# A change to a kernel

A Trainium2 kernel in Tile for eight cores. Each change is traced through the code before it is run; then its result is given, and at the end why.

## The inputs

From the reference program:

~~~python
D_MODEL = 1024
BATCH = 1
SEQ = 1024
DEPTH = 1
CHUNK = 64
MIX_W = D_MODEL
FOX_W = MIX_W // 2
LRU_W = MIX_W - FOX_W
FOX_HEADS = 8
FOX_HD = FOX_W // FOX_HEADS
LRU_BLOCKS = 8
LRU_BW = LRU_W // LRU_BLOCKS
LRU_C = 8.0
CONV_K = 4
D_FF = 4 * D_MODEL
Q_BLOCK = 128
LN_EPS = 1e-5
DN_ALPHA = (2.0 * DEPTH) ** 0.25
DN_BETA = (8.0 * DEPTH) ** -0.25
Q_OFF = 0
K_OFF = Q_OFF + FOX_W
V_OFF = K_OFF + FOX_W
LX_OFF = V_OFF + FOX_W
LG_OFF = LX_OFF + LRU_W
FG_OFF = LG_OFF + LRU_W
IN_COLS = FG_OFF + FOX_HEADS
kernel_name = "fox_rglru_macaron_deepnorm_block"
_drawn_inputs = setup_float32
def setup_float32(seed: int = 0) -> dict:
    key = jax.random.key(0)
    ks = iter(jax.random.split(key, 32))
    f32 = jnp.float32
    def nrm(shape, scale):
        return jax.random.normal(next(ks), shape, f32) * scale
    d_in, d_ff = D_MODEL ** -0.5, D_FF ** -0.5
    x = jax.random.normal(next(ks), (BATCH, SEQ, D_MODEL), f32)
    w_in = nrm((DEPTH, D_MODEL, IN_COLS), d_in)
    w_in = w_in.at[:, :, V_OFF:V_OFF + FOX_W].multiply(DN_BETA)
    a0 = jax.random.uniform(next(ks), (DEPTH, LRU_W), f32, 0.9, 0.999)
    p = a0 ** (1.0 / LRU_C)
    lru_lambda = jnp.log(p) - jnp.log1p(-p)
    return {
        "x": x,
        "ffn1_w_gate": nrm((DEPTH, D_MODEL, D_FF), d_in),
        "ffn1_w_up": nrm((DEPTH, D_MODEL, D_FF), d_in),
        "ffn1_w_down": nrm((DEPTH, D_FF, D_MODEL), d_ff * DN_BETA),
        "ln1_g": 1.0 + nrm((DEPTH, D_MODEL), 0.02),
        "ln1_b": nrm((DEPTH, D_MODEL), 0.02),
        "w_in": w_in,
        "b_forget": 3.0 + nrm((DEPTH, FOX_HEADS), 0.1),
        "conv_w": nrm((DEPTH, CONV_K, LRU_W), CONV_K ** -0.5),
        "conv_b": nrm((DEPTH, LRU_W), 0.02),
        "rg_wa": nrm((DEPTH, LRU_BLOCKS, LRU_BW, LRU_BW), LRU_BW ** -0.5),
        "rg_ba": nrm((DEPTH, LRU_BLOCKS, LRU_BW), 0.02),
        "rg_wx": nrm((DEPTH, LRU_BLOCKS, LRU_BW, LRU_BW), LRU_BW ** -0.5),
        "rg_bx": nrm((DEPTH, LRU_BLOCKS, LRU_BW), 0.02),
        "lru_lambda": lru_lambda,
        "w_out": nrm((DEPTH, MIX_W, D_MODEL), (MIX_W ** -0.5) * DN_BETA),
        "ln2_g": 1.0 + nrm((DEPTH, D_MODEL), 0.02),
        "ln2_b": nrm((DEPTH, D_MODEL), 0.02),
        "ffn2_w_gate": nrm((DEPTH, D_MODEL, D_FF), d_in),
        "ffn2_w_up": nrm((DEPTH, D_MODEL, D_FF), d_in),
        "ffn2_w_down": nrm((DEPTH, D_FF, D_MODEL), d_ff * DN_BETA),
        "ln3_g": 1.0 + nrm((DEPTH, D_MODEL), 0.02),
        "ln3_b": nrm((DEPTH, D_MODEL), 0.02),
    }
def setup_float32(seed=0):
    import zlib
    import numpy as np
    out = dict(_drawn_inputs(seed))
    spreads = {}
    factors = {'ln1_g': 2.671,
     'b_forget': 64.0,
     'rg_ba': 30.05,
     'rg_bx': 28.697,
     'ln2_g': 2.831,
     'ln2_b': 2.847,
     'ln3_g': 7.538,
     'ln3_b': 7.769}
    for name, (base, spread) in spreads.items():
        noise = np.random.default_rng([zlib.crc32(name.encode()), seed]).standard_normal(out[name].shape)
        drawn = base * np.exp(spread * noise) if base else spread * noise
        out[name] = __import__('jax').numpy.asarray(drawn.astype(out[name].dtype))
    for name, factor in factors.items():
        out[name] = (out[name] * factor).astype(out[name].dtype)
    return out
def setup_inputs():
    return {k: jnp.asarray(v).astype(jnp.bfloat16) for k, v in setup_float32(0).items()}
~~~

## The kernel

This version passes the check below.

~~~python
from concourse import mybir, bass, libnrt
import concourse.tile as tile
from concourse.kernels.custom_comms.operand import DstId, remote_transfer
BF = mybir.dt.bfloat16
F32 = mybir.dt.float32
AF = mybir.ActivationFunctionType
ALU = mybir.AluOpType
AX = mybir.AxisListType
POOL = mybir.EngineType.Pool
SYNC = mybir.DependencyInfo(mybir.DependencyClass.Sync, mybir.DependencyReason.DATA)
ALPHA = 2.0 ** 0.25
EPS = 1e-5
NEG = -1e30
SLOT = 322
def input_shard_spec():
    head = ("hbm", "core_a", "core_b")
    return {
        "ffn1_w_gate": (None, None, "hbm"),
        "ffn1_w_up": (None, None, "hbm"),
        "ffn1_w_down": (None, "hbm", None),
        "ffn2_w_gate": (None, None, "hbm"),
        "ffn2_w_up": (None, None, "hbm"),
        "ffn2_w_down": (None, "hbm", None),
        "b_forget": (None, "hbm"),
        "conv_w": (None, None, head),
        "conv_b": (None, head),
        "rg_wa": (None, head, None, None),
        "rg_ba": (None, head, None),
        "rg_wx": (None, head, None, None),
        "rg_bx": (None, head, None),
        "lru_lambda": (None, head),
    }
def core_of(arm, rank):
    dst = arm.logical - arm.logical % 8 + rank
    ph = libnrt.logical_to_physical_core_id(dst, node_id_4=arm.node_id_4, trn_type="TRN2")
    pa = libnrt.PhysicalAddress.from_phys(ph, node_id=arm.node_id_4)
    return pa, libnrt.get_dma_mask_from_physical(int(arm) % 128, ph)
def engines_from(arm, rank):
    src = arm.logical - arm.logical % 8 + rank
    ph = libnrt.logical_to_physical_core_id(src, node_id_4=arm.node_id_4, trn_type="TRN2")
    return bin(libnrt.get_dma_mask_from_physical(ph, int(arm) % 128)).count("1")
def pair_send(tc, cc, sem, dst, src):
    for arm in tc.SwitchCoreId([POOL], n=128):
        pa, mask = core_of(arm, (arm.logical % 8) ^ 1)
        cc.remote_dma(dst, src, remote_sem=sem, pid=pa.pnc, routing_id=pa.rid, dma_engine_mask=mask)
    cc.wait_inc(sem, 16, acquire=[dst])
def group_send(tc, cc, sem, dst, src):
    for arm in tc.SwitchCoreId([POOL], n=128):
        me = arm.logical % 8
        a, h = me >> 1, me & 1
        dests = []
        for b in range(4):
            pa, mask = core_of(arm, 2 * b + h)
            dests.append((bin(mask).count("1"), b, pa, mask))
        dests.sort(key=lambda t: (t[0], t[1]))
        used, transfers = 0, []
        for _, b, pa, mask in dests:
            take = 0
            for e in range(16):
                if mask >> e & 1 and not used >> e & 1 and bin(take).count("1") < 4:
                    take |= 1 << e
            assert bin(take).count("1") == 4
            used |= take
            transfers.append(
                remote_transfer(
                    dst_ids=[DstId(rid=pa.rid, pnc=pa.pnc)],
                    dma_engine_mask=take,
                    remote_sem=sem.sem,
                    src=src[:, b, :],
                    dst=dst[:, a, :],
                )
            )
        cc.remote_dma_fused(transfers)
    cc.wait_inc(sem, 16, acquire=[dst])
def kernel(tc, ins, outs):
    nc = tc.nc
    V, S, G, T = nc.vector, nc.scalar, nc.gpsimd, nc.tensor
    with (
        tc.sbuf_pool(name="const", bufs=1) as cp,
        tc.sbuf_pool(name="wts", bufs=13) as wp,
        tc.sbuf_pool(name="keep", bufs=1) as kp,
        tc.sbuf_pool(name="tmp", bufs=1) as tp,
        tc.psum_pool(name="pf", bufs=3) as pf,
        tc.psum_pool(name="py", bufs=2) as py,
        tc.psum_pool(name="pm", bufs=3) as pm,
    ):
        queue = []
        def load(out, in_, paced=True):
            ins = nc.sync.dma_start(out=out, in_=in_)
            if paced and len(queue) > 1:
                tc.add_manual_dep(ins.ins, queue[-2].ins.name, SYNC, reason="few loads ahead of an exchange")
            queue.append(ins)
        def load_gate_up(n):
            gu = []
            for c in range(4):
                pair = []
                for nm in ("gate", "up"):
                    d = ins[f"ffn{n}_w_{nm}"][0].rearrange("(k p) c -> p k c", p=128)
                    pair.append((wp.tile([128, 8, 512], BF, name=f"w{nm}{n}{c}", tag="w"), d))
                for lo in (0, 256):
                    for t, d in pair:
                        for k in (0, 4) if n == 2 else (0,):
                            e = k + 4 if n == 2 else 8
                            load(t[:, k:e, lo : lo + 256], d[:, k:e, c * 512 + lo : c * 512 + lo + 256], n == 2)
                        if n == 1 and not pids:
                            pids.append(nc.sync.partition_id())
                            load_x(0)
                if n == 1 and c == 0:
                    load_x(1)
                gu.append([t for t, _ in pair])
            return gu
        def load_down(n):
            d = ins[f"ffn{n}_w_down"][0].rearrange("(k p) c -> p k c", p=128)
            dn = []
            for col in range(2):
                for kh in range(2):
                    t = wp.tile([128, 8, 512], BF, name=f"wd{n}{col}{kh}", tag="w")
                    step = 2 if n == 2 else 4
                    for lo in range(0, 8, step):
                        load(t[:, lo : lo + step, :],
                             d[:, 8 * kh + lo : 8 * kh + lo + step, col * 512 : (col + 1) * 512], n == 2 or col > 0)
                    dn.append(t)
            return dn
        xs, pids = [], []
        def load_x(half):
            xr = kp.tile([128, 1024], BF, name=f"x{half}", tag=f"x{half}")
            load(xr[:], ins["x"][0][bass.ds((pids[0] // 2) * 128 + 512 * half, 128), :], False)
            xs.append(xr)
        loading = tc.manual_schedule(engines={mybir.EngineType.SP})
        loading.__enter__()
        w1 = (load_gate_up(1), load_down(1))
        wi = [wp.tile([128, 8, 2, 256], BF, name=f"wi{p}", tag="w") for p in range(2)]
        wv = cp.tile([128, 8, 260], BF, name="wv")
        w_in = ins["w_in"][0].rearrange("(k p) c -> p k c", p=128)
        hs = pids[0] % 2
        for k in (0, 4):
            load(wv[:, k : k + 4, 0:256], w_in[:, k : k + 4, bass.ds(hs * 256 + 1024, 256)])
        load(wv[:, :, 256:260], w_in[:, :, bass.ds(hs * 4 + 2560, 4)])
        for j, off in enumerate((0, 512, 1536, 2048)):
            for k in (0, 4):
                load(wi[j // 2][:, k : k + 4, j % 2, :], w_in[:, k : k + 4, bass.ds(hs * 256 + off, 256)])
        lnrow = {}
        def norm_rows(i):
            for c in "gb":
                nm = f"ln{i}_{c}"
                lnrow[nm] = cp.tile([128, 1024], BF, name=f"row_{nm}", tag=f"row{i % 2}{c}")
                load(lnrow[nm][:], ins[nm][0:1, :].to_broadcast([128, 1024]))
        norm_rows(1)
        wo = wp.tile([128, 4, 1024], BF, name="wo", tag="w")
        w_out = ins["w_out"][0]
        for lo, off in ((0, 0), (64, 512)):
            for c in (0, 512):
                load(wo[lo : lo + 64, :, c : c + 512],
                     w_out[bass.ds(hs * 256 + off, 256), c : c + 512].rearrange("(s p) c -> p s c", p=64))
        norm_rows(2)
        w2 = (load_gate_up(2), load_down(2))
        loading.__exit__(None, None, None)
        warm = cp.tile([128, 128], BF, name="warm")
        V.memset(warm[:], 0.0)
        ident = cp.tile([128, 128], BF, name="ident")
        nident = cp.tile([128, 128], BF, name="nident")
        maskq = cp.tile([128, 128], BF, name="maskq")
        maskk = cp.tile([128, 128], BF, name="maskk")
        tri = cp.tile([128, 128], F32, name="tri")
        last = cp.tile([128, 128], F32, name="last")
        hident = cp.tile([128, 128], BF, name="hident")
        for t, val in ((ident, 1.0), (nident, -1.0), (hident, 0.5)):
            V.memset(t[:], val)
            G.affine_select(out=t[:], in_=t[:], pattern=[[-1, 128]], compare_op=ALU.is_equal,
                            fill=0.0, base=0, channel_multiplier=1)
        V.memset(maskq[:], 0.0)
        G.affine_select(out=maskq[:], in_=maskq[:], pattern=[[-1, 128]], compare_op=ALU.is_ge,
                        fill=NEG, base=0, channel_multiplier=1)
        V.memset(maskk[:], 0.0)
        G.affine_select(out=maskk[:], in_=maskk[:], pattern=[[1, 128]], compare_op=ALU.is_ge,
                        fill=NEG, base=0, channel_multiplier=-1)
        V.memset(tri[:], -1.0)
        G.affine_select(out=tri[:], in_=tri[:], pattern=[[1, 128]], compare_op=ALU.is_ge,
                        fill=0.0, base=0, channel_multiplier=-1)
        V.memset(last[:], 1.0)
        G.affine_select(out=last[:], in_=last[:], pattern=[[0, 128]], compare_op=ALU.is_ge,
                        fill=0.0, base=-127, channel_multiplier=1)
        vec = cp.tile([40, 128], BF, name="vec")
        V.memset(vec[:], 0.0)
        for i, nm in enumerate(("ln1_g", "ln1_b", "ln2_g", "ln2_b")):
            nc.gpsimd.dma_start(out=vec[8 * i : 8 * i + 8, :], in_=ins[nm][0].rearrange("(k p) -> k p", p=128))
        for lo in (0, 64):
            nc.gpsimd.dma_start(out=vec[32:36, lo : lo + 64], in_=ins["conv_w"][0])
            nc.gpsimd.dma_start(out=vec[36:37, lo : lo + 64], in_=ins["conv_b"][:, :])
            nc.gpsimd.dma_start(out=vec[38:39, lo : lo + 64], in_=ins["lru_lambda"][:, :])
        nc.gpsimd.dma_start(out=vec[37:38, 0:64], in_=ins["rg_ba"][0])
        nc.gpsimd.dma_start(out=vec[37:38, 64:128], in_=ins["rg_bx"][0])
        wax = cp.tile([128, 128], BF, name="wax")
        nc.gpsimd.dma_start(out=wax[64:128, 0:64], in_=ins["rg_wa"][0, 0])
        nc.gpsimd.dma_start(out=wax[64:128, 64:128], in_=ins["rg_wx"][0, 0])
        bfor = cp.tile([128, 4], BF, name="bfor")
        nc.gpsimd.dma_start(out=bfor[:], in_=ins["b_forget"][0:1, :].to_broadcast([128, 4]))
        vecT = cp.tile([128, 40], F32, name="vecT")
        taps = cp.tile([128, 4, 64], BF, name="taps")
        hbias = cp.tile([128, 1], F32, name="hbias")
        csp = cp.tile([128, 2], F32, name="csp")
        lng = {1: vecT[:, 0:8], 2: vecT[:, 16:24]}
        lnb = {1: vecT[:, 8:16], 2: vecT[:, 24:32]}
        def vectors():
            vps = pm.tile([128, 40], BF, name="vps", tag="m")
            T.transpose(vps[:, :], vec[:, :], ident[0:40, 0:40])
            V.tensor_copy(vecT[:], vps[:, :])
            V.tensor_scalar(out=hbias[:], in0=vecT[:, 37:38], scalar1=0.5, scalar2=0.0, op0=ALU.mult, op1=ALU.add)
            S.activation(out=csp[:, 0:1], in_=vecT[:, 38:39], func=AF.Softplus, scale=-1.0)
            table(AF.Tanh)
            for i, m in ((1, -8.0), (0, -4.0)):
                V.tensor_scalar(out=csp[:, i : i + 1], in0=csp[:, 0:1], scalar1=m, scalar2=0.0,
                                op0=ALU.mult, op1=ALU.add)
            for i in range(4):
                V.tensor_scalar(out=taps[64:128, i, :], in0=ident[64:128, 64:128],
                                scalar1=vecT[64:128, 32 + i : 33 + i], scalar2=0.0, op0=ALU.mult, op1=ALU.add)
        def two(shape, dt, name):
            return [kp.tile(shape, dt, name=f"{name}{i}") for i in range(2)]
        rf1, rwo = (two([128, 1024], BF, n) for n in ("rf1", "rwo"))
        rf2 = rf1
        rz = two([128, 4, SLOT], BF, "rz")
        rc = two([128, 4, 2], BF, "rc")
        rm = two([128, 4, 128], BF, "rm")
        ka = kp.tile([128, 1024], BF, name="ka")
        qa = two([128, 512], BF, "qa")
        V.memset(ka[64:128, :], 0.0)
        V.memset(ka[96:97, :], 1.0)
        for t in qa:
            V.memset(t[64:128, :], 0.0)
            V.memset(t[64:67, :], 1.0)
        lxp = kp.tile([128, 3 + 1024], BF, name="lxp")
        V.memset(lxp[64:128, 0:3], 0.0)
        carry = two([128, 5], F32, "carry")
        V.memset(carry[0][:, 0:1], 0.0)
        hcarry = two([128, 1], F32, "hcarry")
        V.memset(hcarry[0][64:128, :], 0.0)
        halves = cp.tile([128, 1], F32, name="halves")
        V.memset(halves[:], -0.5)
        spare = cp.tile([1, 2], F32, name="spare")
        V.memset(spare[:], 0.25)
        ones4 = cp.tile([128, 4], F32, name="ones4")
        V.memset(ones4[:], 1.0)
        def to_columns(src, dst, g=None, b=None):
            p = [pm.tile([128, 4, 128], BF, name="tps", tag="m") for _ in range(2)]
            for k in range(8):
                T.transpose(p[k // 4][:, k % 4, :], src[:, k * 128 : (k + 1) * 128], ident[:])
            if g is None:
                V.tensor_copy(dst[:, 0:4, :], p[0][:])
                S.copy(dst[:, 4:8, :], p[1][:])
            else:
                for k in range(4):
                    V.tensor_scalar(out=dst[:, k, :], in0=p[0][:, k, :], scalar1=g[:, k : k + 1],
                                    scalar2=b[:, k : k + 1], op0=ALU.mult, op1=ALU.add)
                    S.activation(out=dst[:, k + 4, :], in_=p[1][:, k, :], func=AF.Identity,
                                 scale=g[:, k + 4 : k + 5], bias=b[:, k + 4 : k + 5])
        def table(func):
            S.activation(out=spare[:, 1:2], in_=spare[:, 0:1], func=func)
        def gate_up(w, xT, hT, landed):
            def evacuate(i, ps):
                th = tp.tile([128, 256], F32, name="th", tag="th", bufs=3)
                S.activation(out=th[:], in_=ps[:, 0, :], func=AF.Tanh, scale=0.5)
                V.scalar_tensor_tensor(out=th[:], in0=th[:], scalar=1.0, in1=ps[:, 0, :],
                                       op0=ALU.add, op1=ALU.mult)
                V.scalar_tensor_tensor(out=hT[:, i * 256 : (i + 1) * 256], in0=th[:], scalar=0.25 / ALPHA,
                                       in1=ps[:, 1, :], op0=ALU.mult, op1=ALU.mult)
            waiting = []
            for i in range(8):
                c, bp = divmod(i, 2)
                ps = pf.tile([128, 2, 256], F32, name="ps", tag="f")
                for j in range(2):
                    for b in range(2):
                        blk = 2 * bp + b
                        for k in range(8):
                            T.matmul(ps[:, j, b * 128 : (b + 1) * 128],
                                     w[0][c][j][:, k, blk * 128 : (blk + 1) * 128], xT[:, k, :],
                                     start=k == 0, stop=k == 7)
                    if j == 0:
                        while len(waiting) > (1 if held else 0):
                            evacuate(*waiting.pop(0))
                    yield 1.06, 0, landed(2 * i + j + 1)
                waiting.append((i, ps))
            for one in waiting:
                evacuate(*one)
        def down(w, hT, landed, col, out):
            y = py.tile([128, 512], F32, name="y", tag="y")
            for kb in range(16):
                T.matmul(y[:], hT[:, kb * 128 : (kb + 1) * 128], w[1][2 * col + kb // 8][:, kb % 8, :],
                         start=kb == 0, stop=False)
                if kb % 4 == 3 and kb < 15:
                    yield 1.05, 0, landed(16 + 4 * col + kb // 4 + 1)
            out.append(y)
        def reduce_pair(half, name, cc, sems, column, recv, resid, out):
            while holder:
                yield 0, 0.2, 0
            holder.append(recv)
            snd = tp.tile([128, 1024], BF, name="snd", tag="snd", bufs=2)
            st = tp.tile([128, 2, 6], F32, name="st", tag="st", bufs=2)
            s = tp.tile([128, 1024], F32, name="s", tag="s", bufs=2)
            ys = []
            for n in range(2):
                yield from column(n, ys)
                r = slice(n * 512, (n + 1) * 512)
                T.matmul(ys[n][:], hident[:], resid[:, r], start=False, stop=True)
                S.copy(snd[:, r], ys[n][:])
                pair_send(tc, cc, sems[n], recv[:, r], snd[:, r])
                if n == 0:
                    yield 1.3, 0, 0
            held.append(1)
            marks[half].add(name + " sent")
            yield 1.3, 2.4, 0
            for n in range(2):
                r = slice(n * 512, (n + 1) * 512)
                V.tensor_tensor(out=s[:, r], in0=ys[n][:], in1=recv[:, r], op=ALU.add)
                V.bn_stats(out=st[:, n, :], in_=s[:, r])
            holder.clear()
            mv = tp.tile([128, 2], F32, name="mv", tag="mv", bufs=2)
            V.bn_aggr(out=mv[:], in_=st[:])
            rs = tp.tile([128, 3], F32, name="rs", tag="rs", bufs=2)
            V.tensor_scalar(out=rs[:, 2:3], in0=mv[:, 1:2], scalar1=EPS / ALPHA**2, scalar2=0.0,
                            op0=ALU.add, op1=ALU.add)
            G.tensor_tensor(out=rs[:, 0:1], in0=rs[:, 2:3], in1=halves[:, 0:1], op=ALU.pow)
            V.scalar_tensor_tensor(out=rs[:, 1:2], in0=mv[:, 0:1], scalar=-1.0, in1=rs[:, 0:1],
                                   op0=ALU.mult, op1=ALU.mult)
            xn = tp.tile([128, 1024], BF, name="xn", tag="xn", bufs=2)
            V.tensor_scalar(out=xn[:, 0:640], in0=s[:, 0:640], scalar1=mv[:, 0:1], scalar2=rs[:, 0:1],
                            op0=ALU.subtract, op1=ALU.mult)
            S.activation(out=xn[:, 640:1024], in_=s[:, 640:1024], func=AF.Identity, scale=rs[:, 0:1], bias=rs[:, 1:2])
            out.append(xn)
            marks[half].add(name + " rows")
            yield 0, 4.2, 0
        def layer_norm_mid(i, xn, half, out):
            xT = kp.tile([128, 8, 128], BF, name=f"xT{i}{half}", tag=f"xT{half}")
            to_columns(xn, xT, lng[i], lnb[i])
            def rows():
                ax = kp.tile([128, 1024], BF, name=f"ax{i}{half}", tag=f"ax{half}")
                G.tensor_tensor(out=ax[:], in0=xn[:], in1=lnrow[f"ln{i}_g"][:], op=ALU.mult)
                G.tensor_tensor(out=ax[:], in0=ax[:], in1=lnrow[f"ln{i}_b"][:], op=ALU.add)
                return ax
            out.extend((xT, rows))
            held.clear()
            yield 0.6, 1.3, 0
        def mix_in(cc, half, sems, xT):
            zs = kp.tile([128, 4, SLOT], BF, name=f"zs{half}", tag="zs")
            cs_ = tp.tile([128, 4, 2], BF, name="cs_", tag="cs_", bufs=2)
            G.memset(zs[:, :, 320:322], 1.0)
            vf = pm.tile([128, 260], F32, name="vf", tag="m")
            for k in range(8):
                T.matmul(vf[:], xT[:, k, :], wv[:, k, :], start=k == 0, stop=k == 7)
            f = tp.tile([128, 12], F32, name="f", tag="f", bufs=2)
            V.tensor_tensor(out=f[:, 0:4], in0=vf[:, 256:260], in1=bfor[:], op=ALU.add)
            S.activation(out=f[:, 8:12], in_=f[:, 0:4], func=AF.Softplus, scale=-1.0)
            table(AF.Tanh)
            V.tensor_copy(zs[:, :, 256:320], vf[:, 0:256].rearrange("p (s c) -> p s c", s=4))
            yield 1.1, 0, 0
            for part in range(2):
                zp = []
                for w in range(2):
                    z = pm.tile([128, 2, 128], F32, name="zp", tag="m")
                    for j in range(2):
                        for k in range(8):
                            T.matmul(z[:, j, :], wi[part][:, k, w, j * 128 : (j + 1) * 128],
                                     xT[:, k, :], start=k == 0, stop=k == 7)
                    zp.append(z)
                    if part == 0 and w == 0:
                        cs = pm.tile([128, 4], F32, name="cs", tag="m")
                        T.matmul(cs[:], tri[:], f[:, 8:12], start=True, stop=True)
                        V.tensor_copy(cs_[:].bitcast(F32), cs[:].unsqueeze(2))
                        group_send(tc, cc, sems[0], rc[half][:], cs_[:])
                lo = 64 * part
                for odd in range(2):
                    dst = zs[lo : lo + 64, odd:4:2, :]
                    if part == 0:
                        S.mul(dst[:, :, 0:128], zp[0][64 * odd : 64 * odd + 64], 0.125)
                    else:
                        S.copy(dst[:, :, 0:128], zp[0][64 * odd : 64 * odd + 64])
                    V.tensor_copy(dst[:, :, 128:256], zp[1][64 * odd : 64 * odd + 64])
                if part == 0:
                    yield 2.2, 0, 0
            group_send(tc, cc, sems[1], rz[half][:], zs[:])
            marks[half].add("z sent")
            yield 2.2, 2.2, 0
        def forget_sums(half):
            c = rc[half][:].bitcast(F32)
            own = tp.tile([128, 4, 1], F32, name="c", tag="c", bufs=2)
            V.tensor_copy(own[:], c)
            tot = pm.tile([128, 4], F32, name="tot", tag="m")
            T.matmul(tot[:], last[:], own[:, :, 0], start=True, stop=True)
            V.tensor_tensor_scan(out=carry[half][:, 1:5], data0=ones4[:], data1=tot[:], initial=carry[half][:, 0:1],
                                 op0=ALU.mult, op1=ALU.add)
            if half == 0:
                V.tensor_copy(carry[1][:, 0:1], carry[0][:, 4:5])
            neg = tp.tile([128, 4], F32, name="neg", tag="neg", bufs=2)
            V.scalar_tensor_tensor(out=neg[:], in0=carry[half][:, 0:4], scalar=-1.0, in1=own[:, :, 0],
                                   op0=ALU.mult, op1=ALU.subtract)
            t3 = tp.tile([128, 4, 3], BF, name="t3", tag="t3", bufs=2)
            V.tensor_copy(t3[:, :, 0], neg[:])
            V.tensor_tensor(out=neg[:], in0=neg[:], in1=t3[:, :, 0], op=ALU.subtract)
            V.tensor_copy(t3[:, :, 1], neg[:])
            V.tensor_tensor(out=t3[:, :, 2], in0=neg[:], in1=t3[:, :, 1], op=ALU.subtract)
            yield 0, 1.4, 0
            rows = pm.tile([128, 512], F32, name="rows", tag="m")
            for b in range(4):
                T.matmul(rows[64:67, b * 128 : (b + 1) * 128], t3[:, b, :], ident[:], start=True, stop=True)
            S.copy(ka[64:67, half * 512 : half * 512 + 512], rows[64:67, :])
            yield 0.3, 0.5, 0
        def heads(half, mix):
            yield from forget_sums(half)
            r, q = rz[half], qa[half]
            k0 = t0 = half * 512
            P = slice(64, 128)
            def t(name, dt=F32):
                return tp.tile([128, 512], dt, name=name, tag=name)
            V.tensor_copy(q[0:64, :].rearrange("p (s c) -> p s c", s=4), r[0:64, :, 0:128])
            V.tensor_copy(ka[0:64, k0 : k0 + 512].rearrange("p (s c) -> p s c", s=4), r[0:64, :, 128:256])
            V.tensor_copy(lxp[P, 3 + t0 : 3 + t0 + 512].rearrange("p (s c) -> p s c", s=4), r[P, :, 0:128])
            lg = r[P, :, 128:256]
            g = t("g")
            g4 = g[P, :].rearrange("p (s c) -> p s c", s=4)
            S.activation(out=g4, in_=lg, func=AF.Square)
            G.tensor_scalar(out=g[P, :], in0=g[P, :], scalar1=0.044715, scalar2=1.0, op0=ALU.mult, op1=ALU.add)
            G.tensor_tensor(out=g4, in0=g4, in1=lg, op=ALU.mult)
            yield 0, 1.0, 0
            mx = tp.tile([128, 8], F32, name="mx", tag="mx", bufs=2)
            mb = tp.tile([128, 4], BF, name="mb", tag="mb", bufs=2)
            u = th = a = b = None
            for i in range(4):
                for ch in range(half + 1):
                    sp = pm.tile([128, 512], F32, name="sp", tag="m")
                    n = 512 if ch < half else i * 128
                    lhs = q[0:67, i * 128 : (i + 1) * 128]
                    if n:
                        T.matmul(sp[:, 0:n], lhs, ka[0:67, ch * 512 : ch * 512 + n], start=True, stop=True)
                    if ch == half:
                        d = slice(n, n + 128)
                        T.matmul(sp[:, d], lhs, ka[0:67, k0 + n : k0 + n + 128], start=True, stop=False)
                        T.matmul(sp[:, d], ident[:], maskq[:], start=False, stop=True)
                        n += 128
                    V.reduce_max(out=mx[:, 2 * i + ch : 2 * i + ch + 1], in_=sp[:, 0:n], axis=AX.X)
                if half:
                    V.tensor_tensor(out=mx[:, 2 * i : 2 * i + 1], in0=mx[:, 2 * i : 2 * i + 1],
                                    in1=mx[:, 2 * i + 1 : 2 * i + 2], op=ALU.max)
                if half and i:
                    yield 0.6, 0.8, 0
                if i == 0:
                    cu = pm.tile([128, 512], F32, name="cu", tag="m")
                    for j in range(4):
                        T.matmul(cu[P, :], taps[P, j, :], lxp[P, t0 + j : t0 + j + 512], start=j == 0, stop=j == 3)
                    u = t("u", BF)
                    S.activation(out=u[P, :], in_=cu[P, :], func=AF.Identity, bias=vecT[P, 36:37])
                elif i == 1:
                    gp = pm.tile([128, 512], F32, name="gp", tag="m")
                    T.matmul(gp[:], wax[P, :], u[P, :], start=True, stop=True)
                    th = t("gth")
                    S.activation(out=th[:], in_=gp[:], func=AF.Tanh, scale=0.5, bias=hbias[:])
                    a = t("a")
                    b = t("b")
                    S.activation(out=b[P, :], in_=th[0:64, :], func=AF.Exp, scale=csp[0:64, 1:2], bias=csp[0:64, 1:2])
                    V.tensor_scalar(out=b[P, :], in0=b[P, :], scalar1=-1.0, scalar2=-1.0, op0=ALU.mult, op1=ALU.max)
                    S.activation(out=a[P, :], in_=th[0:64, :], func=AF.Exp, scale=csp[0:64, 0:1], bias=csp[0:64, 0:1])
                    S.activation(out=g[P, :], in_=g[P, :], func=AF.Tanh, scale=0.7978845608028654)
                elif i == 2:
                    S.activation(out=b[P, :], in_=b[P, :], func=AF.Sqrt, bias=1.0)
                    table(AF.Exp)
                    G.tensor_scalar(out=g[P, :], in0=g[P, :], scalar1=1.0, scalar2=0.5, op0=ALU.add, op1=ALU.mult)
                    G.tensor_tensor(out=g4, in0=g4, in1=lg, op=ALU.mult)
                    V.scalar_tensor_tensor(out=th[P, :], in0=th[P, :], scalar=1.0, in1=u[P, :],
                                           op0=ALU.add, op1=ALU.mult)
            V.tensor_copy(mb[:], mx[:, 0:8:2])
            yield 2.0 + half, 2.0 + 2.5 * half, 0
            mr = pm.tile([128, 512], F32, name="mr", tag="m")
            for i in range(4):
                T.matmul(mr[96:97, i * 128 : (i + 1) * 128], mb[:, i : i + 1], nident[:], start=True, stop=True)
            S.copy(q[96:97, :], mr[96:97, :])
            V.scalar_tensor_tensor(out=b[P, :], in0=b[P, :], scalar=0.5, in1=th[P, :], op0=ALU.mult, op1=ALU.mult)
            V.tensor_tensor_scan(out=b[P, :], data0=a[P, :], data1=b[P, :], initial=hcarry[half][P, 0:1],
                                 op0=ALU.mult, op1=ALU.add)
            if half == 0:
                V.tensor_copy(hcarry[1][P, :], b[P, 511:512])
            V.scalar_tensor_tensor(out=mix[P, :, :], in0=g4, scalar=1.0 / ALPHA,
                                   in1=b[P, :].rearrange("p (s c) -> p s c", s=4), op0=ALU.mult, op1=ALU.mult)
            yield 0.2, 0.8, 0
            pts = []
            for j in range(4 * half + 4):
                jj = j - 4 * half
                q0 = max(0, jj) * 128
                sp = pm.tile([128, 512], F32, name="sp", tag="m")
                lhs = ka[0:97, j * 128 : (j + 1) * 128]
                if jj >= 0:
                    T.matmul(sp[:, q0 : q0 + 128], lhs, q[0:97, q0 : q0 + 128], start=True, stop=False)
                    T.matmul(sp[:, q0 : q0 + 128], ident[:], maskk[:], start=False, stop=True)
                    if q0 + 128 < 512:
                        T.matmul(sp[:, q0 + 128 : 512], lhs, q[0:97, q0 + 128 : 512], start=True, stop=True)
                else:
                    T.matmul(sp[:, :], lhs, q[0:97, :], start=True, stop=True)
                pt = tp.tile([128, 512], BF, name="pt", tag="pt", bufs=8)
                S.activation(out=pt[:, q0:512], in_=sp[:, q0:512], func=AF.Exp)
                pts.append(pt)
                if j % 2:
                    yield 0.6, 0.4, 0
            o = pm.tile([128, 4, 65], F32, name="o", tag="m")
            for i in range(4):
                n = 4 * half + i + 1
                for j in range(n):
                    T.matmul(o[:, i, :], pts[j][:, i * 128 : (i + 1) * 128],
                             rz[j // 4][:, j % 4, 256:321], start=j == 0, stop=j == n - 1)
            rcp = tp.tile([128, 4], F32, name="rcp", tag="rcp", bufs=2)
            V.reciprocal(out=rcp[:], in_=o[:, :, 64])
            on = tp.tile([128, 4, 64], BF, name="on", tag="on", bufs=2)
            V.scalar_tensor_tensor(out=on[:], in0=o[:, :, 0:64], scalar=1.0 / ALPHA,
                                   in1=rcp[:].unsqueeze(2).to_broadcast([128, 4, 64]), op0=ALU.mult, op1=ALU.mult)
            yield 0.5 + half, 0.9, 0
            ot = pm.tile([64, 4, 128], BF, name="ot", tag="m")
            for i in range(4):
                T.transpose(ot[:, i, :], on[:, i, :], ident[:])
            V.tensor_copy(mix[0:64, :, :], ot[:])
            yield 0.3, 0, 0
        def mix_out(half, n, out):
            y = py.tile([128, 512], F32, name="yo", tag="y")
            for s in range(4):
                T.matmul(y[:], rm[half][:, s, :], wo[:, s, n * 512 : (n + 1) * 512], start=s == 0, stop=False)
            out.append(y)
            yield from ()
        def finish(cc, sems, half, xn):
            ob = kp.tile([128, 1024], BF, name=f"ob{half}", tag=f"x{half}")
            width = 1024 // len(sems)
            for n, sem in enumerate(sems):
                r = slice(n * width, (n + 1) * width)
                V.tensor_tensor(out=ob[:, r], in0=xn[:, r], in1=lnrow["ln3_g"][:, r], op=ALU.mult)
                V.tensor_tensor(out=ob[:, r], in0=ob[:, r], in1=lnrow["ln3_b"][:, r], op=ALU.add)
                for arm in tc.SwitchCoreId([POOL], n=128):
                    me = arm.logical % 8
                    a, hh = me >> 1, me & 1
                    rows = slice(64 * hh, 64 * hh + 64)
                    pa, mask = core_of(arm, 0)
                    cc.remote_dma(fin[half][rows, a, r], ob[rows, r], remote_sem=sem,
                                  pid=pa.pnc, routing_id=pa.rid, dma_engine_mask=mask)
                    if me == 0:
                        cc.wait_inc(sem, sum(engines_from(arm, k) for k in range(8)), acquire=[fin[half][:, :, r]])
                nc.sync.dma_start(
                    out=outs[0][0][512 * half : 512 * half + 512, r].rearrange("(a p) d -> p a d", p=128),
                    in_=fin[half][:, :, r],
                )
        fin = []
        holder = []
        held = []
        mixs = two([128, 4, 128], BF, "mixs")
        stack = []
        def exchange(sems, bufs):
            if stack:
                stack.pop().__exit__(None, None, None)
            block = tc.collective(replica_groups=[list(range(8))], shared_outs=[t[:] for t in bufs], sems=sems)
            cc = block.__enter__()
            stack.append(block)
            return cc
        cc1 = exchange(6, (rf1[0], rf1[1], rc[0], rz[0]))
        later = {}
        def second():
            if "2" not in later:
                later["2"] = exchange(8, (rm[0], rwo[0], rc[1], rz[1], rm[1], rwo[1]))
            return later["2"]
        def third():
            if "3" not in later:
                later["3"] = exchange(7, (rf2[0], rf2[1], fin[0], fin[1]))
            return later["3"]
        def landed1(i):
            return 15.2 + 1.6 * i - 1.0
        def landed2(i):
            return 70 + 2.0 * i
        marks = [set(), set()]
        def ffn(n, half, xT, out):
            w, landed = ((w1, landed1), (w2, landed2))[n - 1]
            hT = tp.tile([128, 2048], BF, name=f"hT{n}{half}", tag="hT", bufs=2)
            yield from gate_up(w, xT, hT, landed)
            out.append(lambda col, l: down(w, hT, landed, col, l))
        def chain(half):
            xT0 = kp.tile([128, 8, 128], BF, name=f"xT0{half}", tag=f"xT{half}")
            to_columns(xs[half], xT0)
            yield 0.8, 0.8, landed1(0)
            l = []
            yield from ffn(1, half, xT0, l)
            column, l, m = l[0], [], []
            def column1(n, out):
                yield from column(n, out)
                if half == 0 and n == 0:
                    vectors()
            yield from reduce_pair(half, "ffn1", cc1, cc1.sems[4 * half : 4 * half + 2], column1, rf1[half], xs[half], l)
            marks[half].add("ffn1")
            yield from layer_norm_mid(1, *l, half, m)
            cc = cc1 if half == 0 else second()
            xT, rows = m
            yield from mix_in(cc, half, cc.sems[2:4] if half == 0 else cc.sems[3:5], xT)
            yield from heads(half, mixs[half])
            cc = second()
            sems = cc.sems[0:3] if half == 0 else cc.sems[5:8]
            group_send(tc, cc, sems[0], rm[half][:], mixs[half][:])
            marks[half].add("mixed")
            ax = rows()
            yield 0, 2.0, 0
            l, m = [], []
            yield from reduce_pair(half, "mix", cc, sems[1:], lambda n, out: mix_out(half, n, out), rwo[half], ax, l)
            marks[half].add("out")
            yield from layer_norm_mid(2, *l, half, m)
            xT, rows = m
            ax = rows()
            marks[half].add("ffn2")
            l = []
            yield from ffn(2, half, xT, l)
            while half == 0 and "ffn2" not in marks[1]:
                yield 0, 0.3, 0
            if not fin:
                fin.extend(wp.tile([128, 4, 1024], BF, name=f"fin{i}", tag="w") for i in range(2))
                for i in range(2):
                    G.memset(fin[i][:], 0.0)
                norm_rows(3)
            cc = third()
            m = []
            yield from reduce_pair(half, "out", cc, cc.sems[3 * half : 3 * half + 2], l[0], rf2[half], ax, m)
            held.clear()
            finish(cc, cc.sems[2:3] if half == 0 else cc.sems[5:7], half, *m)
        def rank(half):
            return (("ffn1" not in marks[half] or "ffn2" in marks[half]), half)
        engines = {mybir.EngineType.PE, mybir.EngineType.DVE, mybir.EngineType.Activation}
        with tc.manual_schedule(engines=engines):
            wps = pf.tile([128, 512], F32, name="wps", tag="f")
            for i in range(40):
                T.matmul(wps[:, 0:128], warm[:], warm[:], start=True, stop=True)
            running = {h: chain(h) for h in range(2)}
            ready = {0: 0.0, 1: 19.5}
            now = 13.8
            def step(h):
                nonlocal now
                try:
                    cost, wait, at = next(running[h])
                except StopIteration:
                    del running[h]
                    return
                now += cost
                ready[h] = max(now + wait, at)
            def merge(done):
                nonlocal now
                while running and not done():
                    able = [h for h in running if ready[h] <= now]
                    if able:
                        step(min(able, key=rank))
                    else:
                        now = min(ready[h] for h in running)
            def until(h, mark):
                nonlocal now
                while mark not in marks[h]:
                    now = max(now, ready[h])
                    step(h)
            merge(lambda: "z sent" in marks[0])
            until(1, "ffn1 sent")
            until(0, "mixed")
            until(1, "ffn1 rows")
            until(0, "mix sent")
            until(1, "z sent")
            until(0, "ffn2")
            merge(lambda: False)
            stack.pop().__exit__(None, None, None)
~~~

## The check

Each version is built for the chip and then run in the instruction-level simulator with its race detector on. The run must end, and the outputs must be finite and agree with the reference within bounds. A version can fail by a data race, a semaphore race, a deadlock, NaN or inf, wrong values, a read of memory that it has not written, or a refusal by the build. The simulator fills memory that was never written with NaN and refuses most reads of bytes that still belong to an earlier tile. Tile gives a tile its slot at its first write; tiles of one tag take their slots in the order in which the code first writes them, while other ready work may be reordered; a deadlock over slots is found when the kernel is built. The race detector takes semaphore waits and drains, with what follows from them, as order. Queue order serves between TensorE's matmuls and transposes, except in the row-tile case below; on another engine it does not order a compute instruction's write after an earlier compute instruction's read, whatever the distance. It also counts as data races, when nothing orders them, two engines on one PSUM bank and 32-partition quadrant, reads included; two matmuls from different row tiles of one tiling mode into one bank and quadrant; and two Pool instructions in which different Q7 cores both read or both write the same 16 partitions, the cores being counted from each operand's start partition. A wait on an engine's compute instruction covers its earlier compute instructions. Most reads of SBUF or PSUM bytes last written under another tensor's name are refused, padding included.

## Change 1, to the kernel above

~~~diff
--- before.py
+++ after.py
@@ -77,7 +77,7 @@
     V, S, G, T = nc.vector, nc.scalar, nc.gpsimd, nc.tensor
     with (
         tc.sbuf_pool(name="const", bufs=1) as cp,
-        tc.sbuf_pool(name="wts", bufs=13) as wp,
+        tc.sbuf_pool(name="wts", bufs=11) as wp,
         tc.sbuf_pool(name="keep", bufs=1) as kp,
         tc.sbuf_pool(name="tmp", bufs=1) as tp,
         tc.psum_pool(name="pf", bufs=3) as pf,
@@ -129,7 +129,7 @@
         loading = tc.manual_schedule(engines={mybir.EngineType.SP})
         loading.__enter__()
         w1 = (load_gate_up(1), load_down(1))
-        wi = [wp.tile([128, 8, 2, 256], BF, name=f"wi{p}", tag="w") for p in range(2)]
+        wi = [cp.tile([128, 8, 2, 256], BF, name=f"wi{p}", tag=f"wi{p}") for p in range(2)]
         wv = cp.tile([128, 8, 260], BF, name="wv")
         w_in = ins["w_in"][0].rearrange("(k p) c -> p k c", p=128)
         hs = pids[0] % 2
@@ -306,6 +306,8 @@
                 if n == 0:
                     yield 1.3, 0, 0
             held.append(1)
+            if name == "ffn1":
+                table(AF.Softplus)
             marks[half].add(name + " sent")
             yield 1.3, 2.4, 0
             for n in range(2):
@@ -351,6 +353,7 @@
             S.activation(out=f[:, 8:12], in_=f[:, 0:4], func=AF.Softplus, scale=-1.0)
             table(AF.Tanh)
             V.tensor_copy(zs[:, :, 256:320], vf[:, 0:256].rearrange("p (s c) -> p s c", s=4))
+            marks[half].add("gates")
             yield 1.1, 0, 0
             for part in range(2):
                 zp = []
@@ -404,15 +407,15 @@
             S.copy(ka[64:67, half * 512 : half * 512 + 512], rows[64:67, :])
             yield 0.3, 0.5, 0
         def heads(half, mix):
-            yield from forget_sums(half)
             r, q = rz[half], qa[half]
             k0 = t0 = half * 512
             P = slice(64, 128)
+            yield from forget_sums(half)
+            V.tensor_copy(lxp[P, 3 + t0 : 3 + t0 + 512].rearrange("p (s c) -> p s c", s=4), r[P, :, 0:128])
+            V.tensor_copy(q[0:64, :].rearrange("p (s c) -> p s c", s=4), r[0:64, :, 0:128])
+            V.tensor_copy(ka[0:64, k0 : k0 + 512].rearrange("p (s c) -> p s c", s=4), r[0:64, :, 128:256])
             def t(name, dt=F32):
                 return tp.tile([128, 512], dt, name=name, tag=name)
-            V.tensor_copy(q[0:64, :].rearrange("p (s c) -> p s c", s=4), r[0:64, :, 0:128])
-            V.tensor_copy(ka[0:64, k0 : k0 + 512].rearrange("p (s c) -> p s c", s=4), r[0:64, :, 128:256])
-            V.tensor_copy(lxp[P, 3 + t0 : 3 + t0 + 512].rearrange("p (s c) -> p s c", s=4), r[P, :, 0:128])
             lg = r[P, :, 128:256]
             g = t("g")
             g4 = g[P, :].rearrange("p (s c) -> p s c", s=4)
@@ -422,7 +425,12 @@
             yield 0, 1.0, 0
             mx = tp.tile([128, 8], F32, name="mx", tag="mx", bufs=2)
             mb = tp.tile([128, 4], BF, name="mb", tag="mb", bufs=2)
-            u = th = a = b = None
+            cu = pf.tile([128, 512], F32, name="cu", tag="f")
+            for j in range(4):
+                T.matmul(cu[P, :], taps[P, j, :], lxp[P, t0 + j : t0 + j + 512], start=j == 0, stop=j == 3)
+            u = t("u", BF)
+            S.activation(out=u[P, :], in_=cu[P, :], func=AF.Identity, bias=vecT[P, 36:37])
+            th = a = b = None
             for i in range(4):
                 for ch in range(half + 1):
                     sp = pm.tile([128, 512], F32, name="sp", tag="m")
@@ -441,14 +449,8 @@
                                     in1=mx[:, 2 * i + 1 : 2 * i + 2], op=ALU.max)
                 if half and i:
                     yield 0.6, 0.8, 0
-                if i == 0:
-                    cu = pm.tile([128, 512], F32, name="cu", tag="m")
-                    for j in range(4):
-                        T.matmul(cu[P, :], taps[P, j, :], lxp[P, t0 + j : t0 + j + 512], start=j == 0, stop=j == 3)
-                    u = t("u", BF)
-                    S.activation(out=u[P, :], in_=cu[P, :], func=AF.Identity, bias=vecT[P, 36:37])
-                elif i == 1:
-                    gp = pm.tile([128, 512], F32, name="gp", tag="m")
+                if i == 1:
+                    gp = pf.tile([128, 512], F32, name="gp", tag="f")
                     T.matmul(gp[:], wax[P, :], u[P, :], start=True, stop=True)
                     th = t("gth")
                     S.activation(out=th[:], in_=gp[:], func=AF.Tanh, scale=0.5, bias=hbias[:])
@@ -470,7 +472,7 @@
             mr = pm.tile([128, 512], F32, name="mr", tag="m")
             for i in range(4):
                 T.matmul(mr[96:97, i * 128 : (i + 1) * 128], mb[:, i : i + 1], nident[:], start=True, stop=True)
-            S.copy(q[96:97, :], mr[96:97, :])
+            V.tensor_copy(q[96:97, :], mr[96:97, :])
             V.scalar_tensor_tensor(out=b[P, :], in0=b[P, :], scalar=0.5, in1=th[P, :], op0=ALU.mult, op1=ALU.mult)
             V.tensor_tensor_scan(out=b[P, :], data0=a[P, :], data1=b[P, :], initial=hcarry[half][P, 0:1],
                                  op0=ALU.mult, op1=ALU.add)
@@ -560,6 +562,11 @@
             return later["2"]
         def third():
             if "3" not in later:
+                norm_rows(3)
+                for i in range(2):
+                    fin.append(cp.tile([128, 4, 1024], BF, name=f"fin{i}", tag=f"wi{i}"))
+                    for b in range(4):
+                        load(fin[i][:, b, :], ins["x"][0][128 * b : 128 * b + 128, :])
                 later["3"] = exchange(7, (rf2[0], rf2[1], fin[0], fin[1]))
             return later["3"]
         def landed1(i):
@@ -607,11 +614,6 @@
             yield from ffn(2, half, xT, l)
             while half == 0 and "ffn2" not in marks[1]:
                 yield 0, 0.3, 0
-            if not fin:
-                fin.extend(wp.tile([128, 4, 1024], BF, name=f"fin{i}", tag="w") for i in range(2))
-                for i in range(2):
-                    G.memset(fin[i][:], 0.0)
-                norm_rows(3)
             cc = third()
             m = []
             yield from reduce_pair(half, "out", cc, cc.sems[3 * half : 3 * half + 2], l[0], rf2[half], ax, m)
@@ -654,7 +656,10 @@
             until(0, "mixed")
             until(1, "ffn1 rows")
             until(0, "mix sent")
+            until(1, "gates")
+            until(0, "mix rows")
             until(1, "z sent")
             until(0, "ffn2")
+            merge(lambda: "mix sent" in marks[1])
             merge(lambda: False)
             stack.pop().__exit__(None, None, None)
~~~

### Trace

1. Hunks in the diff's order.
 - `wts` pool: `bufs=13` becomes 11, so tag "w" has 11 slots of 8 KiB.
 - `wi[0]`, `wi[1]` leave tag "w" for `cp`, tags `wi0`, `wi1`.
 - `reduce_pair`: a `table(AF.Softplus)` for "ffn1", on `spare`.
 - `mix_in`: mark "gates".
 - `heads`: the copies out of `rz` are reordered.
 - `cu` moves before the `i` loop and `gp` stays in it; both go from `pm`/"m" to `pf`/"f".
 - `q[96:97]` is written by VectorE instead of ScalarE.
 - `third()`: `norm_rows(3)`, then `fin` in `cp` under tags `wi0`/`wi1`, filled by DMA from `x`. The old `wp` tiles and Pool memsets go.
 - Schedule: `until(1, "gates")`, `until(0, "mix rows")` and one more `merge`.

2. Space. Two 8 KiB slots leave `wp`. Two 8 KiB tiles (8·2·256·2 bytes) enter `cp`, and `fin` is 4·1024·2 = 8192 bytes in the same tags. The sum is unchanged.

3. Tag "w" tiles in write order: 1-8 are gate/up of ffn1, c = 0..3; 9-12 are `wd1`; 13 is `wo`; 14-21 are gate/up of ffn2; 22-25 are `wd2` 00, 01, 10, 11. That makes 25 tiles over 11 slots, so tile n needs n − 11 of the earlier tiles released. Before the change there were 27 tiles up to `wd2` over 13 slots. Tile 27 then needed 14 releases, which `w1` (12) and `wi` (2) could give.

4. First trip: tile 12 (`wd1` 11) needs one release. The earliest is gate c0, whose last reader is half 1's `gate_up` at i=1, j=0. Is that issued on PE before half 0's column 1, kb=8? The issue order is fixed by the Python model inside `manual_schedule(engines=engines)`, which includes PE. Running it:
 - Half 0's step k is gated at 14.2+1.6k.
 - Half 1 becomes ready at 19.5 and fills gaps: its gate steps 1, 2, 3 come near 21.9, 25.1 and 28.3, its ninth near 47.6.
 - Half 0 reaches column 1, kb=8 near 49.7.

 Half 1 has read gate c0 long before, so tile 12 can land. This place is satisfied.

5. Middle: tile 13 (`wo`) needs two releases, gate and up c0, also given by half 1's step 4. Tiles 14-23 need up to 12, all of `w1`, and the last of these are read by half 1's `down`, which `until(1, "ffn1 sent")` issues before any ffn2 work. Tile 24 (`wd2` 10) needs 13: `w1` plus `wo`. `wo` is last read by half 1's `mix_out`, before "ffn2" enters `marks[1]`. Half 0 waits for that mark at `while half == 0 and "ffn2" not in marks[1]` before its `down`. Closed.

6. Last: tile 25 (`wd2` 11) needs 14 releases. `w1` and `wo` give 13. The 11 tiles then live are 14-24, all ffn2 weights: eight gate/up and three down. So a gate/up tile of ffn2 must be released. The earliest is gate c0 (tile 14), read at `w[0][c][j]` for i=0 and i=1, j=0, by both halves. Its last reader is half 1's gate step 3. Does PE issue that before half 0's column 1, kb=8, which reads `w[1][2 * col + kb // 8]` = `w[1][3]`, tile 25?

7. Model times for the end:
 - `until(0, "ffn2")` ends near 101.3 with half 0's first gate step issued.
 - In the merge half 1 runs `heads` with rank False, ahead of half 0's rank True. Half 0 fills gaps and finishes its 16 gate steps near 123, while half 1 is still among its `pt` blocks.
 - Half 0 then polls with `yield 0, 0.3, 0`. The `merge(lambda: "mix sent" in marks[1])` stop only re-enters the same loop.
 - Half 1 goes on through `o`, `ot`, `mix_out` (1.3+1.3+2.4), rows (4.2) and `layer_norm_mid`, and sets "ffn2" near 140.

8. The step that sets `marks[1]` "ffn2" runs on into `gate_up` until its first yield: one gate step, i=0, j=0. It costs 1.06. Half 0's poll was due within 0.3, so it is able. Both ranks are now (True, half), and `min` takes half 0. `holder` is empty, since half 1's mix `reduce_pair` ran `holder.clear()` before "mix rows".

9. Half 0 then issues `third()` and `down` column 0. Its yields are `1.05, 0, landed(...)` with `landed2(17)` = 104 up to `landed2(23)` = 116, all below 140, and `1.3, 0, 0` between columns. Each leaves `ready[0] = now`, so half 0 wins every choice. No other gate step of half 1 is issued before half 0's column 1, kb=8..15. Could a modest error in the times rescue it? Half 1 would need "ffn2" by about 112, and at 110 it is still in the score loop. The margin is over 25.

10. The cycle: half 0's kb=8 matmul waits for the load of tile 25. That load waits for a slot, the earliest being tile 14's. Tile 14's release waits for half 1's matmuls at i=1, j=0, which stand behind the kb=8 matmul in PE's fixed order. Other gate/up tiles are read by half 1 later still. The three live down tiles are read by half 1's `down`, which comes even later. Nothing breaks the cycle.

11. Was the old code exposed the same way? There only `fin[1]`, the 29th tile, needed a release from ffn2 (16 = 12+2+1+1). Its writer was a Pool memset, while PE could go on from half 0's `down` to half 1's gate steps. PE itself did not wait for that slot, so the old count is consistent with passing.

12. Remaining places.
 - `cu`/`gp` in "f" (3 slots): at most two `ps` tiles await evacuation; `cu` takes the third and is freed by its `S.activation` at once, and `gp` likewise by the Tanh.
 - `V.tensor_copy` from `mr[96:97]` reads PSUM on VectorE, which is legal.
 - `fin` is fully written by four DMAs per tile, after the last `wi` reads by half 1's `mix_in`.
 - `row1` tags are reused after both `rows()` of ln1.
 - `lxp`, `q` and `ka` still have their copies before use.

13. Weighing: only the slot cycle is a fault, and it holds on every schedule with PE in written order. The forecast is a deadlock over tag "w", met when the kernel is built.

Verdict before the run: it deadlocks (chance of passing: 4 in 100).

### Result

The version deadlocked.

~~~text
concourse.bass_interp.DeadlockException: Deadlock detected!
Tile wd211_241 (needed by I-242, InstDMACopy from kernel.py::89) is waiting for a slot of tag 'w' of pool 'wts' (bufs=11); all of that tag's slots are held by wd200_226, wd201_231, wd210_236, wgate20_186, wgate21_196, wgate22_206, wgate23_216, wup20_187, wup21_197, wup22_207, wup23_217.
If the tiles on a line above must be live at the same time, raise bufs= for their tag or give some of them another tag.
Core 0, ins I-243, InstDMACopy from kernel.py::89 deadlocked waiting for instruction I-242, InstDMACopy from kernel.py::89 to start in instruction I-243
Core 0, ins I-244, InstDMACopy from kernel.py::89 deadlocked waiting for instruction I-242, InstDMACopy from kernel.py::89 to complete in instruction I-244
Core 0, ins I-3898, InstDMACopy from kernel.py::89 deadlocked waiting for instruction I-3896, InstDMACopy from concourse/kernels
~~~

## Trying a fix

Step 10 already found this cycle. The message's `wd211_241`, needed by I-242, is its tile 25, and the eleven holders from `wgate20_186` to `wd210_236` are its tiles 14-24. Half 1's third ffn2 gate step must precede half 0's `down`; a twelfth 8 KiB slot would not fit.

~~~diff
--- before.py
+++ after.py
@@ -612,6 +612,9 @@
             marks[half].add("ffn2")
             l = []
-            yield from ffn(2, half, xT, l)
-            while half == 0 and "ffn2" not in marks[1]:
+            for n, turn in enumerate(ffn(2, half, xT, l)):
+                if n == 2:
+                    marks[half].add("ffn2 c0")
+                yield turn
+            while half == 0 and "ffn2 c0" not in marks[1]:
                 yield 0, 0.3, 0
             cc = third()
~~~

The third yield follows half 1's matmuls at i=1, j=0, so PE has passed the last reader of `wgate20` before half 0's `down`, and `wd211` gets the fourteenth release. Half 1 then holds one `ps` of three, which `down` does not use. Space stays unchanged. The poll cannot stall, since half 1 steps between polls. The remaining risk is a fault hidden behind this one, in the `fin` loads or the third exchange's start. Chance of passing: 86 in 100.

The patched version passed the check.

The run confirms that three ffn2 gate steps of half 1 ahead of half 0's `down` end the deadlock; nothing ran on a chip. "must precede half 0's `down`" is too strict: only column 1 from kb=8 reads `w[1][3]`. The patch cures the fault, keeps all of change 1, and gives up starting column 0 before half 1's second and third gate steps. No other place needs mending.

## Why change 1 failed

Tile gives a slot at first write, in the order in which the code writes the tag's tiles, and `tc.manual_schedule(engines=engines)` fixes TensorE's order, so a release has to come from a reader issued ahead of the matmul that needs the new tile. With 11 slots the load of `wd211`, the 25th tile, needs 14 releases; `w1` and `wo` give 13, and the earliest other one, that of `wgate20`, waits for a matmul of half 1 that stands behind half 0's kb=8 matmul. With 13 slots that load was protected: it was the 27th tile, and `w1` and the two `wi` tiles gave its 14 releases.

On a chip. The build stops while the instructions are being ordered, so no program exists and nothing reaches a chip.

The trace in hindsight. The forecast of a deadlock was right. The count in step 6 and the order in steps 8 to 10 decided it, and step 11 holds too: with 13 slots `fin[0]`, the 28th tile, needs 15 releases, which `w1`, `wi` and `wo` give, while `fin[1]`, the 29th, needs 16; the last 1 in the sum "12+2+1+1" is the one from ffn2. Steps 7 to 9 rest on model times reckoned by hand. The pass of the patched version supports the order in them, since all that it does is put two more of half 1's gate steps ahead of half 0's `third()` and `down`. The buffers and operands of step 12 ran in the patched version and passed there.

To carry over. When a change lowers `bufs` of a tag or moves tiles out of it, list the tag's tiles in write order. For each tile beyond the number of slots, see whether the releases that it needs come, in any fixed engine order, before the first instruction that writes the tile or waits for its contents.
